# Two-layer trunk: gated feed-forward blocks with a delta-rule and state-space mixer

A Trainium2 kernel in Tile, and a series of changes to it. Each change is traced through the code, then its result is given.

Each layer runs a feed-forward block, a mixer and a second feed-forward block on 512 tokens of width 1024, with weights streamed by `nc.sync` into `raw` tiles and split into `hi` and `lo` parts, so that a product with them is three PE matmuls. Nearly all working tiles are 2 KiB-per-partition `ar` tiles from one arena of 71 slots, and transposes and small products use the four `bg` banks. The mixer traces its work through Python generators that take turns: `gen_pair` for two pairs of heads, `gen_s5` for four state-space chunks, and `main1` and `main2` for projections and outputs. `gen_prep` builds the state-space tables, largely on POOL and DVE, and stores them in a DRAM tile that `gen_s5` loads later. Tile derives the semaphores from the accesses of each tile, while `order`, `pin` and `prio` only steer the sequence of instructions.

## The inputs

The reference program's inputs, by name, type and shape:

~~~text
x: float32 [1, 512, 1024]
c: float32 [1, 1024]
w_mod: float32 [2, 1024, 9216]
b_mod: float32 [2, 9216]
ff1_norm_pre: float32 [2, 1024]
ff1_norm_post: float32 [2, 1024]
ff1_w_in: float32 [2, 1024, 5632]
ff1_w_out: float32 [2, 2816, 1024]
mix_norm_pre: float32 [2, 1024]
mix_norm_post: float32 [2, 1024]
mix_w_in: float32 [2, 1024, 2568]
conv_w: float32 [2, 4, 1536]
a_log: float32 [2, 4]
dt_bias: float32 [2, 4]
gdn_norm_w: float32 [2, 128]
s5_a_re: float32 [2, 32, 64]
s5_a_im: float32 [2, 32, 64]
s5_log_dt: float32 [2, 32]
s5_b_re: float32 [2, 32, 64, 16]
s5_b_im: float32 [2, 32, 64, 16]
s5_c_re: float32 [2, 32, 16, 64]
s5_c_im: float32 [2, 32, 16, 64]
s5_d: float32 [2, 32, 16]
s5_w_glu: float32 [2, 512, 512]
mix_w_out: float32 [2, 1024, 1024]
ff2_norm_pre: float32 [2, 1024]
ff2_norm_post: float32 [2, 1024]
ff2_w_in: float32 [2, 1024, 5632]
ff2_w_out: float32 [2, 2816, 1024]
~~~

## The kernel

This version passes the check below. Parts that the changes do not touch are left out, as marked.

~~~python
from contextlib import ExitStack, nullcontext
import concourse.bass as bass
import concourse.tile as tile
from concourse import mybir
from concourse._compat import with_exitstack
F32 = mybir.dt.float32
F32R = mybir.dt.float32r
I32 = mybir.dt.int32
AF = mybir.ActivationFunctionType
ALU = mybir.AluOpType
PSUM = bass.MemoryType.PSUM
DRAM = bass.MemoryType.DRAM
P = 128
T = 512
HT = 256
KD = 8
NF = 22
PASSES = ((0, 7), (7, 14), (14, 22))
UFF = 2 * NF + NF
UMIX = 20 + 2 + 8
ULAYER = 2 * UFF + UMIX
EPS = 1e-6
ROUND = 12582912.0
MASKED = -1048576.0
BASE = 16
NSLOT = 71
NHALF = 3
NSMALL = {1: 12, 2: 16, 4: 16, 8: 13, 16: 6, 128: 11}
V_NORM = 0
V_BMOD = 48
V_CONV = 120
V_GNW = 168
V_DTB = 169
V_ALOG = 185
NVEC = 201
S_ARE, S_AIM, S_LDT = 0, 16, 32
S_BRE, S_BIM, S_CRE, S_CIM, S_D2 = 0, 64, 128, 192, 256
C_ID, C_ONE, C_TRI, C_SUF, C_NEG = 0, 128, 256, 384, 512
C_BD = 640
C_BS = 672
C_LV = 704
ORDER = "2u3"
C_GM = 736
C_E = C_GM + 2
NCST = C_E + BASE
@with_exitstack
def trunk(ctx: ExitStack, tc: tile.TileContext, x_d, c, wmod, wun, vecs, wab, s5p, cst_d, out, depth=2):
    nc = tc.nc
    PE, ACT, DVE, POOL = nc.tensor, nc.scalar, nc.vector, nc.gpsimd
    const = ctx.enter_context(tc.tile_pool(name="const", bufs=1))
    big = ctx.enter_context(tc.tile_pool(name="big", bufs=1))
    vec_p = ctx.enter_context(tc.tile_pool(name="vec", bufs=2))
    ar_p = ctx.enter_context(tc.tile_pool(name="arena", bufs=NSLOT))
    hf_p = ctx.enter_context(tc.tile_pool(name="half", bufs=NHALF))
    raw_p = ctx.enter_context(tc.tile_pool(name="raw", bufs=4))
    sm_p = ctx.enter_context(tc.tile_pool(name="small", bufs=4))
    pw_p = ctx.enter_context(tc.tile_pool(name="prep", bufs=1))
    ps_mm = ctx.enter_context(tc.tile_pool(name="psmm", bufs=4, space=PSUM))
    ps_bg = ctx.enter_context(tc.tile_pool(name="psbg", bufs=4, space=PSUM))
    dr_p = ctx.enter_context(tc.tile_pool(name="dram", bufs=1, space=DRAM))
    def slot(name, dt=F32):
        return ar_p.tile([P, T], dt, tag="ar", name=name)
    def small(n, name):
        return sm_p.tile([P, n], F32, tag=f"s{n}", name=name, bufs=NSMALL[n])
    def mmps(name):
        return ps_mm.tile([P, T], F32, tag="mm", name=name)
    def bgps(name):
        return ps_bg.tile([P, T], F32, tag="bg", name=name)
    def q4(t):
        return t.rearrange("p (c i) -> p c i", c=4)
    def col(t, n):
        return t.rearrange("p (a b) -> p a b", b=1).to_broadcast([P, t.shape[1], n])
    def rep(t, n):
        return t.rearrange("p (a b) -> p a b", a=1).to_broadcast([P, n, t.shape[1]])
    x = big.tile([P, 4, 1024], F32, name="x")
    scr = big.tile([P, T], F32, name="scr")
    cst = const.tile([P, NCST], F32, name="cst")
# ... lines 78 to 87 left out
    cb = const.tile([P, 1024], F32, name="cb")
    identr = const.tile([P, P], F32R, name="identr")
    sufr = const.tile([P, P], F32R, name="sufr")
    negr = const.tile([P, P], F32R, name="negr")
    def rest():
        behind(nc.scalar.dma_start(out=cst[:, 2 * P:], in_=cst_d[:, 2 * P:]))
        POOL.tensor_copy(identr, ident)
        POOL.tensor_copy(sufr, suf)
        POOL.tensor_copy(negr, cst[:, C_NEG:C_NEG + P])
    after = {}
    def behind(i):
        if "act" in after:
            order(i, after["act"])
        return i
    def order(i, j):
        tc.add_manual_dep(i.ins, j.ins.name, mybir.DependencyInfo(
            mybir.DependencyClass.NoSync, mybir.DependencyReason.DATA), reason="off the critical path")
    first = {}
    junk = const.tile([P, P], F32, name="junk")
# ... lines 107 to 109 left out
    def load_vec(l):
        vec[l] = vec_p.tile([P, NVEC], F32, tag="vec", name=f"vec{l}")
        behind(nc.scalar.dma_start(out=vec[l], in_=vecs[l]))
        mod[l] = vec_p.tile([P, 72], F32, tag="mod", name=f"mod{l}")
    def gen_mod(l, tiles):
        for n in tiles:
            w = raw_p.tile([P, 1024], F32, tag="raw", name=f"wm{l}_{n}")
            nc.sync.dma_start(out=w, in_=wmod[l, n])
            m = small(1, f"ma{l}_{n}")
            DVE.scalar_tensor_tensor(w, w, 1.0, cb, op0=ALU.mult, op1=ALU.mult, accum_out=m)
            DVE.tensor_tensor(mod[l][:, n:n + 1], m, vec[l][:, V_BMOD + n:V_BMOD + n + 1], op=ALU.add)
            yield
    def modvec(l, i):
        return mod[l][:, 8 * i:8 * i + 8]
    def scale_pre(l, s):
        A = vec_p.tile([P, 8], F32, tag="A", name=f"A{l}_{s}")
        DVE.scalar_tensor_tensor(A, modvec(l, 3 * s + 1), 1.0, vec[l][:, V_NORM + 16 * s:V_NORM + 16 * s + 8],
                                 op0=ALU.add, op1=ALU.mult)
        DVE.tensor_scalar(A, A, 32.0, None, op0=ALU.mult)
        return A
    def scale_post(l, s):
        G = vec_p.tile([P, 8], F32, tag="G", name=f"G{l}_{s}")
# ... lines 132 to 135 left out
        gt = pw_p.tile([P, P], F32, tag="gt", name=f"Gt{l}_{s}")
        DVE.tensor_copy(gt[0:8], ps[0:8, 0:P])
        d = dr_p.tile([1, 1024], F32, tag="grow", name=f"Gd{l}_{s}", bufs=2)
# ... lines 139 to 144 left out
    def prio(n):
        return tc.high_priority(n) if n else nullcontext()
    def traced():
        return nc.cur_bb.bb.instructions
    def pin(start, engines):
        last = {}
        for i in traced()[start:]:
            if i.engine in engines:
                if i.engine in last:
                    tc.add_manual_dep(i, last[i.engine].name, mybir.DependencyInfo(
                        mybir.DependencyClass.NoSync, mybir.DependencyReason.DATA), reason="program order")
                last[i.engine] = i
    def spread(units, **gens):
        bg.extend([g, n / units, 0.0] for g, n in gens.values())
    def tick():
        for e in list(bg):
            e[2] += e[1]
            while e[2] >= 1:
                e[2] -= 1
                if next(e[0], bg) is bg:
                    bg.remove(e)
                    break
    def drain():
        while bg:
            for e in list(bg):
                if next(e[0], bg) is bg:
                    bg.remove(e)
    class Weights:
        def __init__(self):
            self.i = self.p = 0
            self.q = {}
            self.late = []
        def load(self):
            l, n = divmod(self.p, ULAYER)
            raw = raw_p.tile([P, 1024], F32, tag="raw", name=f"w{l}_{n}")
            nc.sync.dma_start(out=raw, in_=wun[l, n])
            self.p += 1
            return raw
        def high(self, raw, nm):
            hi = [slot(f"wh{nm}_{j}", F32R) for j in range(2)]
            for j in range(2):
                ACT.copy(hi[j], raw[:, j * T:j * T + T])
            return hi
        def low(self, raw, hi, nm):
            lo = [slot(f"wl{nm}_{j}", F32R) for j in range(2)]
            for j in range(2):
                n = nm % ULAYER - UFF
                e = POOL if 16 <= n < 26 else DVE
                e.tensor_tensor(lo[j], raw[:, j * T:j * T + T], hi[j].bitcast(F32), op=ALU.subtract)
            return lo
        def prep(self):
            nm = self.p
            raw = self.load()
            hi = self.high(raw, nm)
            self.q[nm] = (hi, self.low(raw, hi, nm))
        def prefetch(self, n, defer=0):
            for i in range(n):
                if self.p < depth * ULAYER:
                    if i < n - defer:
                        self.prep()
                    else:
                        nm = self.p
                        raw = self.load()
                        self.late.append((raw, self.high(raw, nm), nm))
        def lows(self):
            for raw, hi, nm in self.late:
                self.q[nm] = (hi, self.low(raw, hi, nm))
            self.late.clear()
        def get(self, look):
            self.lows()
            while self.p < min(depth * ULAYER, self.i + 1 + look):
                self.prep()
            self.i += 1
            return self.q.pop(self.i - 1)
    W = Weights()
    def mm3(ps, w, j, h, sl, start, stop):
        hi, lo = [t[j // 4][:, j % 4 * P:j % 4 * P + P] for t in w]
        PE.matmul(ps, hi, h[0][:, sl], start=start, stop=False)
        PE.matmul(ps, hi, h[1][:, sl], start=False, stop=False)
        mark["pe"] = PE.matmul(ps, lo, h[0][:, sl], start=False, stop=stop)
    def mmo(ps, w, g, tg, start, stop):
        hi, lo = w
        gh, gl = [t[:, tg * P:tg * P + P] for t in g]
        PE.matmul(ps, gh, hi, start=start, stop=False)
        PE.matmul(ps, gh, lo, start=False, stop=False)
        mark["pe"] = PE.matmul(ps, gl, hi, start=False, stop=stop)
# ... lines 231 to 244 left out
    HALF = (slice(0, HT), slice(HT, T))
    FULL = slice(0, T)
    def half(name):
        return hf_p.tile([P, HT], F32, tag="hf", name=name)
    def warm(n):
        for _ in range(n):
            PE.matmul(first["spare"], ones, cst[:, :2 * P], start=True, stop=True)
    def new_h(name):
        return [(slot(f"{name}h{k}", F32R), slot(f"{name}l{k}", F32R)) for k in range(KD)]
    class Out:
        def __init__(self, l, s, name, part):
            self.name = name
            self.G = scale_post(l, s)
            self.last = l == depth - 1 and s == 2
            self.part = part
            self.r, self.y = {}, {}
            self.n = {}
            self.next = (l, s + 1) if s < 2 else (l + 1, 0)
            self.h = None
# ... lines 264 to 303 left out
        def norm(self, s, name):
            v = small(1, name + "v")
            DVE.tensor_scalar(v, s[:, 0:1], s[:, 1:2], 1024 * EPS, op0=ALU.add, op1=ALU.add)
            return rsqrt(v, name)
        def turn(self, i, hp, w0, w1):
            start = mark["n"]
            def upto(n):
                while mark["n"] < start + n:
                    yield
            if self.h is None:
                l, s = self.next
                self.A, self.sh = scale_pre(l, s), modvec(l, 3 * s)
                self.h = new_h(self.name + "h")
            banks = {}
            for j, w in enumerate((w0, w1)):
                yield from upto(w)
                tg = 2 * i + j
                for k in range(KD):
                    b, c = divmod(k, 2)
                    if b not in banks:
                        banks[b] = bgps(f"{self.name}t{i}{b}")
                    t = PE.transpose(banks[b][:, c * HT + j * P:c * HT + j * P + P],
                                     self.n[tg][k // 4][:, k % 4 * P:k % 4 * P + P], ident)
                    if k == 0:
                        order(t, mark["pe"])
                    if j and c:
                        with prio(hp):
                            self.evac(banks[b], b, i)
                    if k % 2:
                        yield
                del self.n[tg]
        def evac(self, bank, b, i):
            (p0, p1), ks = (bank[:, :HT], bank[:, HT:]), (2 * b, 2 * b + 1)
            (h0, l0), (h1, l1) = [[t[:, HALF[i]] for t in self.h[k]] for k in ks]
            A0, A1 = [self.A[:, k:k + 1] for k in ks]
            s0, s1 = [self.sh[:, k:k + 1] for k in ks]
            t0, t1 = [half(f"{self.name}t{i}{k}") for k in ks]
            DVE.tensor_scalar(t1, p1, A1, s1, op0=ALU.mult, op1=ALU.add)
            ACT.activation(h0, p0, AF.Identity, scale=A0, bias=s0)
            DVE.scalar_tensor_tensor(t0, p0, A0, h0.bitcast(F32), op0=ALU.mult, op1=ALU.subtract)
            ACT.copy(h1, t1)
            DVE.tensor_tensor(l1, t1, h1.bitcast(F32), op=ALU.subtract)
            ACT.activation(l0, t0, AF.Identity, bias=s0)
    side = []
    mark = {"n": 0}
    def step():
        mark["n"] += 1
        while side:
            try:
                next(side[0])
                break
            except StopIteration:
                side.pop(0)
    def flush():
        while side:
            step()
    def finish(o, i):
        if i == 0:
            W.prefetch(6 if o.part else 6, 0 if o.part else 2)
        else:
            W.prefetch(2 if o.part else 2)
        if not o.last:
            if o.part:
                a = ((24,36) if i else (12, 24)) if o.next[1] else ((24,36) if i else (12, 24))
            else:
                a = (16,34) if i else (16, 26)
            side.append(o.turn(i, (200 if i else 400) if o.next[1] == 1 else (200 if i else 400), *a))
    def tail_ff(o, nk, gl):
        hold = {}
        for i in range(2):
            a, b = 2 * i, 2 * i + 1
            for dh, tg in ((0, a), (1, a), (0, b), (1, b)):
                ps = mmps(f"{o.name}d{tg}{dh}")
                for kk in range(nk):
                    u, j = divmod(dh * nk + kk, 2)
                    if u not in hold:
                        hold[u] = W.get(min(2, 7 - u))
                    mmo(ps, [t[j] for t in hold[u]], gl[kk], tg, kk == 0, kk == nk - 1)
                    step()
                o.add(tg, dh, ps, 400)
            flush()
            finish(o, i)
    def tail_mix(o, yk, pso, fin):
        def w(dh, n):
            u, j = divmod(dh * KD + n, 2)
            return [t[j] for t in hold_w[u]]
        while len(fin[0]) < 4:
            yield
        ACT.activation(junk[:, 0:1], junk[:, 0:1], AF.Silu)
        for tg in range(2):
            for dh in range(2):
# ... lines 395 to 412 left out
    KO = (4, 5, 6, 7, 0, 1, 2, 3)
    hold_w = {}
    LOOK = 3
    def ff(l, s, h):
        name = f"f{l}{s}"
        part = {}
        def getw(look=LOOK, ticks=True):
            w = W.get(look)
            if ticks:
                tick()
            return w
        def evac(j, sl, pg, pu, g):
            n = sl.stop - sl.start
            sg = (half if n == HT else slot)(f"{name}sg{j}")
            ACT.activation(sg, pg[:, :n], AF.Silu)
            DVE.tensor_tensor(sg, sg, pu[:, :n], op=ALU.mult)
            after["act"] = ACT.copy(g[0][:, sl], sg)
            DVE.tensor_tensor(g[1][:, sl], sg, g[0].bitcast(F32)[:, sl], op=ALU.subtract)
        g = {}
        def newg(j):
            g[j] = (slot(f"{name}gh{j}", F32R), slot(f"{name}gl{j}", F32R))
# ... lines 434 to 477 left out
                    def unit(kk):
                        u, j = divmod(dh * nk + kk, 2)
                        if u not in hold:
                            hold[u] = getw(ticks=dh == 1)
                        return [t[j] for t in hold[u]]
# ... lines 483 to 495 left out
    def gen_prep(l):
        sp = pw_p.tile([P, 48], F32, tag="sp", name=f"sp{l}")
        behind(nc.sync.dma_start(out=sp, in_=s5p[l, :, 0:48]))
        def tiny(nm):
            return pw_p.tile([P, 16], F32, tag="t" + nm, name=f"t{nm}{l}")
        def mul(o, a, b):
            DVE.tensor_tensor(o, a, b, op=ALU.mult)
        def add(o, a, b):
            DVE.tensor_tensor(o, a, b, op=ALU.add)
        def sub(o, a, b):
            DVE.tensor_tensor(o, a, b, op=ALU.subtract)
        def ts(o, a, s1, s2, o0, o1):
            DVE.tensor_scalar(o, a, s1, s2, op0=o0, op1=o1)
        t1, t2 = tiny("1"), tiny("2")
        def cm(nm, ar, ai, br, bi):
            orr, oi = tiny(nm + "r"), tiny(nm + "i")
            mul(t1, ar, br)
            mul(t2, ai, bi)
            sub(orr, t1, t2)
            mul(t1, ar, bi)
            mul(t2, ai, br)
            add(oi, t1, t2)
            return orr, oi
# ... lines 519 to 521 left out
        neg[l] = vec_p.tile([P, 16], F32, tag="neg", name=f"neg{l}")
# ... lines 523 to 559 left out
        r4 = vec_p.tile([P, 16], F32, tag="r4", name=f"r4{l}")
# ... lines 561 to 581 left out
        for i in range(6):
            en.append(cm(f"e{8 << i}", *en[-1], *en[-1]))
            yield
        if l == 0:
            s5d["t"] = dr_p.tile([4, P, 7 * T], F32, tag="s5d", name="s5d")
        dram = s5d["t"]
        gm = cst[:, C_GM:C_GM + 2]
        def pmul(o, a, b):
            POOL.tensor_tensor(o, a, b, op=ALU.mult)
        if l == 0:
            zero = slot("zero")
            POOL.memset(zero, 0.0)
            for ch in range(4):
                behind(nc.sync.dma_start(out=dram[ch, :, 0:5 * T].rearrange("p (i n) -> p i n", i=5),
                                         in_=rep(zero, 5)))
                yield
            zero = None
        def params(ch):
            t = pw_p.tile([P, 384], F32, tag="bc", name=f"pr{l}{ch}bc")
            behind(nc.sync.dma_start(out=t, in_=s5p[l, :, 48 + 384 * ch:432 + 384 * ch]))
            return t
        def close(ch, nm, w, c, er, ei, c0r, c0n, dd, qg, diag):
            wr, wi, cr, cn = w[:, 0:256], w[:, 256:512], c[:, 0:256], c[:, 256:512]
            for i, v in enumerate((cr, cn)):
                diag(2 + i, lambda g: v.rearrange("p (q n) -> p q n", q=4)[64 * g:64 * g + 64])
            nc.sync.dma_start(out=dram[ch, :, 5 * T:6 * T], in_=er)
            nc.sync.dma_start(out=dram[ch, :, 6 * T:7 * T], in_=ei)
            yield
            mb = [slot(nm + f"m{i}") for i in range(2)]
            for i, v in enumerate((wr, wi)):
                ps = bgps(nm + f"mb{i}")
                for q in range(4):
                    PE.transpose(q4(ps)[0:64, q], v[:, 64 * q:64 * q + 64], ident)
                ACT.copy(mb[i][0:64], ps[0:64])
            ps = bgps(nm + "g")
            for q in range(4):
                o, sq = ps[0:64, 32 * q:32 * q + 32], slice(64 * q, 64 * q + 64)
                PE.matmul(o, wr[:, sq], c0r[:, 32 * q:32 * q + 32], start=True, stop=False)
                PE.matmul(o, wi[:, sq], c0n[:, 32 * q:32 * q + 32], start=False, stop=True)
            gs = pw_p.tile([P, P], F32, tag="gs", name=nm + "gs")
            gq = lambda v: v.rearrange("p (g q h) -> p q g h", q=4, g=2)
            ACT.copy(gq(gs[0:32]), qg(ps[0:32, 0:P]))
            DVE.tensor_tensor(gq(gs[32:64]), qg(ps[32:64, 0:P]), qg(dd[32:64]), op=ALU.add)
            yield
            for i in range(2):
                diag(i, lambda g: mb[i][0:64].rearrange("p (q g n) -> p q g n", q=4, g=2)[:, :, g])
            for t in range(4):
                for g in range(2):
                    o = 4 * T + P * t + 64 * g
                    nc.sync.dma_start(out=dram[ch, 64 * g:64 * g + 16 * t + 16, o:o + 64],
                                               in_=gs[48 - 16 * t:64, 64 * g:64 * g + 64])
            yield
        bc = params(0)
        rest = None
        for ch in range(4):
            qs = slice(4 * ch, 4 * ch + 4)
            def a2(v):
                return col(v[:, qs], 16)
            def q3(v):
                return v.rearrange("p (q h) -> p q h", h=16)
            def part_h(off):
                return q3(bc[:, off:off + 64])
            def at(v, t):
                return v.rearrange("p (q t h) -> p t q h", q=4, t=4)[:, t]
            def gmask(o, v):
                pmul(o.rearrange("p (q g h) -> p q g h", q=4, g=2),
                     v.rearrange("p q (a h) -> p q a h", a=1).to_broadcast([P, 4, 2, 16]),
                     gm.rearrange("p (a g b) -> p a g b", a=1, b=1).to_broadcast([P, 4, 2, 16]))
            def diag(i, src, ch=ch):
                for g in range(2):
                    v = dram[ch, 64 * g:64 * g + 64, i * T:i * T + T].rearrange("p (q g n) -> p q g n", q=4, g=2)
                    nc.sync.dma_start(out=v[:, :, g], in_=src(g))
            nm = f"pr{l}{ch}"
            h1 = q3(pw_p.tile([P, 64], F32, tag="k1", name=nm + "k1"))
            h2 = q3(pw_p.tile([P, 64], F32, tag="k2", name=nm + "k2"))
            def step(o_r, o_i, i_r, i_i, m_r, m_i):
                pmul(h1, i_r, m_r)
                pmul(h2, i_i, m_i)
                POOL.tensor_tensor(o_r, h1, h2, op=ALU.subtract)
                pmul(h1, i_r, m_i)
                pmul(h2, i_i, m_r)
                POOL.tensor_tensor(o_i, h1, h2, op=ALU.add)
# ... lines 664 to 673 left out
            c0r = pw_p.tile([P, P], F32, tag="c0r", name=nm + "c0r")
            c0n = pw_p.tile([P, P], F32, tag="c0n", name=nm + "c0n")
            cin = q3(pw_p.tile([P, 64], F32, tag="cin", name=nm + "cin"))
# ... lines 677 to 690 left out
            for t in range(4):
                i_r, i_i = (part_h(S_CRE), cin) if t == 0 else (at(cr, t - 1), at(cn, t - 1))
                step(at(cr, t), at(cn, t), i_r, i_i, a2(a1r), a2(nai))
                yield
                if t == 1 and ch < 3:
                    bc = params(ch + 1)
            er, ei = slot(nm + "er"), slot(nm + "ei")
            POOL.memset(q4(er)[:, :, 0:1], 1.0)
            POOL.memset(q4(ei)[:, :, 0:1], 0.0)
            y1, y2 = slot(nm + "y1"), slot(nm + "y2")
            for i in range(7):
# ... lines 702 to 704 left out
                b_r, b_i = col(en[i][0][:, qs], n), col(en[i][1][:, qs], n)
                lo_r, lo_i = q4(er)[:, :, 0:n], q4(ei)[:, :, 0:n]
                pmul(z1, lo_r, b_r)
                pmul(z2, lo_i, b_i)
                POOL.tensor_tensor(q4(er)[:, :, n:2 * n], z1, z2, op=ALU.subtract)
                pmul(z1, lo_r, b_i)
                pmul(z2, lo_i, b_r)
                POOL.tensor_tensor(q4(ei)[:, :, n:2 * n], z1, z2, op=ALU.add)
                if i > 3:
                    yield
            y1 = y2 = z1 = z2 = None
            rest = close(ch, nm, w, c, er, ei, c0r, c0n, dd, qg, diag)
            w = c = er = ei = wr = wi = cr = cn = c0r = c0n = dd = v = None
            yield
        for _ in range(4):
            yield
        yield from rest
    s5r, s5d, neg = {}, {}, {}
    NPREP = 15 + 4 * 19 + 4
    def gen_s5(l, utc, res, nm0, chunks):
        for ch in chunks:
            while utc[ch] is None:
                yield
            nm = f"{nm0}{ch}"
            def table(i):
                t = slot(nm + f"tb{i}")
                nc.sync.dma_start(out=t, in_=s5d["t"][ch, :, i * T:i * T + T])
                return t
            mbr, mbi, er, ei = table(0), table(1), table(5), table(6)
            ps = bgps(nm + "ut")
            for q in range(4):
                PE.transpose(q4(ps)[:, q], q4(utc[ch])[:, q], ident)
            U = slot(nm + "U")
            ACT.copy(U, ps)
            yield
            vr, vi = bgps(nm + "vr"), bgps(nm + "vi")
            for q in range(4):
                PE.matmul(q4(vr)[:, q], q4(mbr)[:, q], q4(U)[:, q], start=True, stop=True)
            for q in range(4):
                PE.matmul(q4(vi)[:, q], q4(mbi)[:, q], q4(U)[:, q], start=True, stop=True)
            t = [slot(nm + f"t{i}") for i in range(4)]
            DVE.tensor_tensor(t[0], er, vr, op=ALU.mult)
            DVE.tensor_tensor(t[3], ei, vr, op=ALU.mult)
            DVE.tensor_tensor(t[1], ei, vi, op=ALU.mult)
            DVE.tensor_tensor(t[2], er, vi, op=ALU.mult)
            yield
            DVE.tensor_tensor(t[0], t[0], t[1], op=ALU.add)
            POOL.tensor_tensor(t[2], t[2], t[3], op=ALU.subtract)
            yield
            wr, wi = t[1], t[3]
            for q in range(4):
                rr = s5r[l][:, 4 * ch + q:4 * ch + q + 1].to_broadcast([P, P])
                DVE.tensor_tensor_scan(q4(wr)[:, q], rr, q4(t[0])[:, q], 0.0, op0=ALU.mult, op1=ALU.add)
            for q in range(4):
                rr = s5r[l][:, 4 * ch + q:4 * ch + q + 1].to_broadcast([P, P])
                DVE.tensor_tensor_scan(q4(wi)[:, q], rr, q4(t[2])[:, q], 0.0, op0=ALU.mult, op1=ALU.add)
            yield
            cr, cn, dm = table(2), table(3), table(4).rearrange("p (t g q h) -> p q g t h", t=4, g=2, q=4)
            g = [t[0], t[2], slot(nm + "g2"), slot(nm + "g3")]
            DVE.tensor_tensor(g[0], er, wr, op=ALU.mult)
            DVE.tensor_tensor(g[1], ei, wi, op=ALU.mult)
            DVE.tensor_tensor(g[2], er, wi, op=ALU.mult)
            POOL.tensor_tensor(g[3], ei, wr, op=ALU.mult)
            yield
            sr, si = t[1], t[3]
            POOL.memset(q4(sr)[:, :, 0:1], 0.0)
            POOL.memset(q4(si)[:, :, 0:1], 0.0)
            DVE.tensor_tensor(q4(sr)[:, :, 1:], q4(g[0])[:, :, :P - 1], q4(g[1])[:, :, :P - 1], op=ALU.subtract)
            POOL.tensor_tensor(q4(si)[:, :, 1:], q4(g[2])[:, :, :P - 1], q4(g[3])[:, :, :P - 1], op=ALU.add)
            yield
            py = bgps(nm + "y")
            for q in range(4):
                PE.matmul(q4(py)[:, q], q4(U)[:, q], dm[:, q], start=True, stop=False)
                PE.matmul(q4(py)[:, q], q4(sr)[:, q], q4(cr)[:, q], start=False, stop=False)
                PE.matmul(q4(py)[:, q], q4(si)[:, q], q4(cn)[:, q], start=False, stop=True)
            ytc = slot(nm + "ytc")
            ACT.activation(ytc.rearrange("p (t a h) -> p a t h", t=4, a=8),
                           py.rearrange("p (a t h) -> p a t h", a=8, t=4), AF.Gelu_apprx_tanh)
            yield
            ps = bgps(nm + "yt")
            for t_ in range(4):
                PE.transpose(q4(ps)[:, t_], q4(ytc)[:, t_], ident)
            y, yh, yl = slot(nm + "yf"), slot(nm + "yh", F32R), slot(nm + "yl", F32R)
            ACT.copy(y.rearrange("p (c t) -> p t c", t=4), q4(ps))
            ACT.copy(yh, y)
            DVE.tensor_tensor(yl, y, yh.bitcast(F32), op=ALU.subtract)
            res[ch] = (y, yh, yl)
            yield
    def gen_decay(gates, decs, name, wait):
        beta, gh, gr, eg = gates
        trig = {}
        for a, b in ((0, 2), (2, 4)):
            for hd in range(a, b):
                hs = slice(4 * hd, 4 * hd + 4)
                trig[hd] = [slot(f"{name}h{hd}tg{i}", F32R) for i in range(2)]
                for o, i in zip(trig[hd], (gh, gr)):
                    POOL.tensor_tensor(q4(o), rep(tri, 4), col(i[:, hs], P), op=ALU.mult)
            yield
            for hd in range(a, b):
                pg = bgps(f"{name}h{hd}pg")
                PE.matmul(pg, sufr, trig[hd][0], start=True, stop=False)
                PE.matmul(pg, sufr, trig[hd][1], start=False, stop=False)
                PE.matmul(q4(pg), identr, rep(negr, 4), start=False, stop=True)
                dec = decs[hd] = slot(f"{name}h{hd}dec")
                e = ACT.activation(dec, pg, AF.Exp)
            for i in wait:
                order(i, e)
            wait.clear()
        wait.append(None)
    def gen_pair(l, pr, qkv, gates, decs, zs, yk, done, name):
        v = vec[l]
        beta, gh, gr, eg = gates
        hds = (2 * pr, 2 * pr + 1)
        nms = [f"{name}h{hd}" for hd in hds]
        nm = f"{name}g{pr}"
        js = slice(8 * pr, 8 * pr + 8)
        q, k, vv, kt, dec = [[None, None] for _ in range(5)]
        TWO = range(2)
        def e8(t, n):
            return t.rearrange("p (j n) -> p j n", j=8)[:, :, 0:n] if n else t
        def tr(src, n):
            ps = bgps(n)
            for c in range(4):
                PE.transpose(q4(ps)[:, c], q4(src)[:, c], ident)
            return ps
        def mm4(n, a, b):
            ps = bgps(n)
            for c in range(4):
                PE.matmul(q4(ps)[:, c], q4(a)[:, c], q4(b)[:, c], start=True, stop=True)
            return ps
        ss = small(16, nm + "ss")
        for i in TWO:
            while (hds[i], 2) not in qkv:
                yield
            q[i], k[i], vv[i] = [qkv.pop((hds[i], n)) for n in range(3)]
            tk = tr(k[i], nms[i] + "tk")
            for c in range(4):
                ACT.activation(junk, q4(tk)[:, c], AF.Square, accum_out=ss[:, 8 + 4 * i + c:9 + 4 * i + c])
            kt[i] = slot(nms[i] + "kt")
            ACT.copy(kt[i], tk)
            tk = None
            yield
            tq = tr(q[i], nms[i] + "tq")
            for c in range(4):
                ACT.activation(junk, q4(tq)[:, c], AF.Square, accum_out=ss[:, 4 * i + c:4 * i + c + 1])
            tq = None
            yield
        while hds[1] not in decs:
            yield
        dec = [decs.pop(hd) for hd in hds]
        DVE.tensor_scalar(ss, ss, EPS, None, op0=ALU.add)
        s2 = small(8, nm + "s2")
        DVE.reciprocal(s2, ss[:, 8:16])
        DVE.tensor_tensor(s2, s2, beta[:, js], op=ALU.mult)
        yield
        U = [None, None]
        cu, cx = slot(nm + "cu"), slot(nm + "cx")
        ud, xc = [t.rearrange("p (j n) -> p j n", j=8) for t in (cu[:, :HT], cu[:, HT:])]
        xt, pe = [t.rearrange("p (j n) -> p j n", j=8) for t in (cx[:, :HT], cx[:, HT:])]
        for i in TWO:
            pu = mm4(nms[i] + "pu", k[i], k[i])
            U[i] = slot(nms[i] + "U")
            for c in range(4):
                ACT.activation(q4(U[i])[:, c], q4(pu)[:, c], AF.Copy, scale=s2[:, 4 * i + c:4 * i + c + 1])
            pu = None
            DVE.tensor_tensor(U[i], U[i], dec[i], op=ALU.mult)
            for g in range(4):
                gs = slice(32 * g, 32 * g + 32)
                ACT.copy(ud[gs, 4 * i:4 * i + 4], q4(U[i])[gs, :, gs])
        nb = 32 // BASE
        uc = small(8 * BASE, nm + "uc")
        DVE.tensor_tensor(pe, ud, rep(cst[:, C_BS:C_BS + 32], 8), op=ALU.mult)
        DVE.tensor_tensor(e8(uc, BASE), pe[:, :, 0:BASE], pe[:, :, BASE:32], op=ALU.add)
        yield
        at = [None, None]
        for i in TWO:
            pa = mm4(nms[i] + "pa", k[i], q[i])
            at[i] = slot(nms[i] + "at")
            DVE.tensor_tensor(at[i], pa, dec[i], op=ALU.mult)
            dec[i] = pa = None
        r16 = rsqrt(ss, nm + "r")
        ir, sq, sp = small(8, nm + "ir"), small(8, nm + "sq"), small(8, nm + "sp")
        DVE.tensor_tensor(ir, ss[:, 8:16], r16[:, 8:16], op=ALU.mult)
        DVE.tensor_scalar(sq, r16[:, 0:8], float(P) ** -0.5, None, op0=ALU.mult)
        DVE.scalar_tensor_tensor(sp, sq, 1.0 / P, sq, op0=ALU.mult, op1=ALU.mult)
        yield
        xb, xs = small(8 * BASE, nm + "xb"), small(8 * BASE, nm + "xs")
# ... lines 892 to 907 left out
        def bg8(n, w):
            return bgps(nm + n)[:, :8 * w].rearrange("p (j n) -> p j n", j=8)
# ... lines 910 to 946 left out
        Z = slot(nm + "Z")
        z8 = Z.rearrange("p (j n) -> p j n", j=8)
        ACT.copy(Z[H2[0]], pt[H2[0]].rearrange("p j n -> p (j n)"))
        X = [slot(n + "X") for n in nms]
# ... lines 951 to 977 left out
        U = Z = z8 = X4 = x4 = pp = px = pt = None
# ... lines 979 to 985 left out
        S = [None, None]
# ... lines 987 to 1054 left out
    def mixer(l, h):
        name = f"m{l}"
        v = vec[l]
        def conv(o, src, m, sl=FULL):
            a, b = sl.start, sl.stop
            w = [v[:, V_CONV + 4 * m + j:V_CONV + 4 * m + j + 1] for j in range(4)]
            ACT.activation(o[:, sl], src[:, sl], AF.Copy, scale=w[3])
            for s in (1, 2, 3):
                i = max(a, s)
                DVE.scalar_tensor_tensor(o[:, i:b], src[:, i - s:b - s], w[3 - s], o[:, i:b], op0=ALU.mult, op1=ALU.add)
            after["act"] = ACT.activation(o[:, sl], o[:, sl], AF.Silu)
            if m % 4 > 1 and None not in wait:
                wait.append(after["act"])
            return o
        wait = []
        wab_f = pw_p.tile([P, 64], F32, tag="wabf", name=name + "wabf")
        nc.sync.dma_start(out=wab_f, in_=wab[l])
        wab_r = pw_p.tile([P, 128], F32R, tag="gs", name=name + "wabr")
# ... lines 1073 to 1104 left out
        def gate(nm, n=16):
            return pw_p.tile([P, n], F32, tag="g" + nm, name=f"{name}g{nm}")
# ... lines 1107 to 1126 left out
        gh = pw_p.tile([P, 16], F32R, tag="ggh", name=name + "ggh")
# ... lines 1128 to 1140 left out
        decs = {}
        wait.clear()
        s5 = [gen_s5(l, utc, s5y, f"{name}s", range(i, 4, 3)) for i in range(3)]
        def main_u():
# ... lines 1145 to 1160 left out
        def main_qkv(hd):
            for i in range(3):
                w = W.get(3)
                ps = mmps(f"{name}p{hd}{i}")
                for k in range(KD):
                    mm3(ps, w, k, h[k], FULL, k == 0, k == KD - 1)
                    if k % 2:
                        yield
                qkv[hd, i] = conv(slot(f"{name}c{hd}{i}"), ps, 4 * i + hd)
        def main1():
            for i in ORDER:
                yield from main_u() if i == "u" else main_qkv(int(i))
        pso = {}
        def main2():
# ... lines 1175 to 1186 left out
            for d in range(4):
# ... lines 1188 to 1197 left out
                DVE.tensor_tensor(y, sg, s5y[d][0], op=ALU.mult)
                ACT.copy(yh, y)
                DVE.tensor_tensor(yl, y, yh.bitcast(F32), op=ALU.subtract)
                yk[4 + d] = (yh, yl)
            s5y.clear()
            while yk[0] is None or yk[1] is None:
                yield
            for dh in range(2):
# ... lines 1206 to 1217 left out
            yield from tail_mix(o, yk, pso, fin)
        o = Out(l, 1, name + "o", None)
        fin = (set(), set())
        mk = lambda pr: gen_pair(l, pr, qkv, gates, decs, zs, yk, fin, name)
        m1, m2 = main1(), main2()
        active = [gen_decay(gates, decs, name, wait), mk(0), *s5]
        m = m1
        started = 1
        done, acc = object(), 0.0
        while active or m is not None:
            for c in list(active):
                if next(c, done) is done:
                    active.remove(c)
            acc += (9,1,2)[0 if m is m1 else 1 if zs[3] is None else 2]
            while acc >= 1:
                acc -= 1
                if m is not None and next(m, done) is done:
                    m = m2 if m is m1 else None
            while started < 2 and (2 * started, 2) in qkv:
                active.append(mk(started))
                started += 1
        return o.h
    def startup_mod(k):
        w = {}
        for n in (8 + k, k):
            for j in range(2):
                w[n, j] = slot(f"wm{n}_{j}")
                nc.sync.dma_start(out=w[n, j], in_=wmod[0, n, :, j * T:j * T + T])
        return w
    def startup_dot(w, n, split, o):
        m = [small(1, f"ma{n}_{j}") for j in range(2)]
        for j in range(2):
            c = cb[:, j * T:j * T + T]
            if j < split:
                POOL.tensor_tensor(w[n, j], w[n, j], c, op=ALU.mult)
                ACT.activation(w[n, j], w[n, j], AF.Copy, accum_out=m[j])
            else:
                DVE.scalar_tensor_tensor(w[n, j], w[n, j], 1.0, c, op0=ALU.mult, op1=ALU.mult, accum_out=m[j])
        return lambda: DVE.tensor_scalar(o, m[0], m[1], vec[0][:, V_BMOD + n:V_BMOD + n + 1], op0=ALU.add, op1=ALU.add)
    def startup(h):
        here = len(traced())
        first["spare"] = bgps("spare")[:, :2 * P]
        load_vec(0)
        wm = {0: startup_mod(0)}
        raw = {0: W.load()}
        wm[1] = startup_mod(1)
        raw[1] = W.load()
        gain = small(8, "x0g")
        sums = small(8, "x0s").rearrange("p (t j) -> p t j", j=2)
        v = small(4, "x0v")
        xs = [slot(f"x0T{k}") for k in range(KD)]
        sq = slot("x0q")
        def xh(tg, j):
            return x[:, tg, j * T:j * T + T]
        def square(e, tg, j):
            o = sums[:, tg, j:j + 1]
            if e is DVE:
                DVE.scalar_tensor_tensor(sq, xh(tg, j), 1.0, xh(tg, j), op0=ALU.mult, op1=ALU.mult, accum_out=o)
            else:
                ACT.activation(scr, xh(tg, j), AF.Square, accum_out=o)
        def silu(i):
            ps = bgps(f"cb{i}")
            PE.matmul(ps, ones[0:1], crow[i][0:1], start=True, stop=True)
            ACT.activation(cb[:, i * T:i * T + T], ps, AF.Silu)
        banks = {}
        def turn(i, b):
            ps = banks[i, b] = bgps(f"x0t{i}{b}")
            for c in range(2):
                k = 2 * b + c
                for t in range(2):
                    PE.transpose(ps[:, c * HT + t * P:c * HT + t * P + P], x[:, 2 * i + t, k * P:k * P + P], ident)
        def copy(e, i, k):
            e(xs[k][:, HALF[i]], banks[i, k // 2][:, k % 2 * HT:k % 2 * HT + HT])
        ACT.activation(junk[:, 0:1], junk[:, 0:1], AF.Silu)
# ... lines 1292 to 1326 left out
        for k in range(KD):
            A = small(1, f"A0_{k}")
# ... lines 1329 to 1378 left out
def _cols(w, n):
    return w.reshape(-1, n, 128).transpose(0, 2, 1)
def pack(inp):
    import numpy as np
    f = {k: np.asarray(v) for k, v in inp.items()}
    L = f["w_mod"].shape[0]
# ... lines 1385 to 1388 left out
    def mt(w, m):
        return w[:, m * P:(m + 1) * P].reshape(KD, P, P).transpose(1, 0, 2).reshape(P, 1024)
    def tiles(w, order):
        t = [w[k * P:(k + 1) * P, d * P:(d + 1) * P] for d, k in order]
        return [np.concatenate(t[i:i + 8], axis=1) for i in range(0, len(t), 8)]
    def halves(w, order):
        t = [w[k * P:(k + 1) * P, d * T:(d + 1) * T] for d, k in order]
        return [np.concatenate(t[i:i + 2], axis=1) for i in range(0, len(t), 2)]
    def ffu(wi, wo, head=False):
        u = []
        if head:
            c = np.concatenate([wi[:, m * P:(m + 1) * P] for j in range(4) for m in (j, NF + j)], axis=1)
            u += tiles(c, [(m, k) for k in range(KD) for m in range(8)])
        for j0, j1 in PASSES:
            for j in range(4 if head and j0 == 0 else j0, j1):
                u += [mt(wi, j), mt(wi, NF + j)]
            u += halves(wo, [(d, k) for d in range(2) for k in range(j0, j1)])
        return u
# ... lines 1407 to 1449 left out
_ORDER = ["x", "c", "wmod", "wun", "vecs", "wab", "s5p", "cst"]
def kernel(**inputs):
# ... lines 1452 to 1457 left out
    for name in _ORDER:
        a = packed[name]
        arrays[f"in_{name}"] = a
        args.append(nc.dram_tensor(f"in_{name}", a.shape, mybir.dt.from_np(a.dtype), kind="ExternalInput").ap())
    args.append(nc.dram_tensor("out_0", (P, 4, 1024), F32, kind="ExternalOutput").ap())
# ... lines 1463 to 1468 left out
~~~

## The check

Each version is built for the chip and then run in the instruction-level simulator with its race detector on. The run must end, and the outputs must be finite and agree with the reference within bounds. A version can fail by a data race (a PSUM bank conflict among them), a semaphore race, a deadlock, NaN or inf, wrong values, a read of memory that it has not written, or a refusal by the build. The simulator fills memory that was never written with NaN and refuses most reads of bytes that still belong to an earlier tile. Tile gives a tile its slot at its first write; tiles of one tag take their slots in the order in which the code first writes them, while other ready work may be reordered; a deadlock over slots is found when the kernel is built.

## Change 1, to the kernel above

~~~diff
--- before.py
+++ after.py
@@ -818,7 +818,7 @@
         nms = [f"{name}h{hd}" for hd in hds]
         nm = f"{name}g{pr}"
         js = slice(8 * pr, 8 * pr + 8)
-        q, k, vv, kt, dec = [[None, None] for _ in range(5)]
+        q, k, vv, kt, kc, dec = [[None, None] for _ in range(6)]
         TWO = range(2)
         def e8(t, n):
             return t.rearrange("p (j n) -> p j n", j=8)[:, :, 0:n] if n else t
@@ -833,22 +833,34 @@
                 PE.matmul(q4(ps)[:, c], q4(a)[:, c], q4(b)[:, c], start=True, stop=True)
             return ps
         ss = small(16, nm + "ss")
+        norms = {}
         for i in TWO:
             while (hds[i], 2) not in qkv:
                 yield
             q[i], k[i], vv[i] = [qkv.pop((hds[i], n)) for n in range(3)]
+            for n, src in enumerate((q[i], k[i])):
+                sq = slot(f"{nms[i]}sq{n}")
+                ACT.activation(sq, src, AF.Square)
+                norms[n, i] = sq
+            sq = None
             tk = tr(k[i], nms[i] + "tk")
-            for c in range(4):
-                ACT.activation(junk, q4(tk)[:, c], AF.Square, accum_out=ss[:, 8 + 4 * i + c:9 + 4 * i + c])
-            kt[i] = slot(nms[i] + "kt")
-            ACT.copy(kt[i], tk)
-            tk = None
-            yield
-            tq = tr(q[i], nms[i] + "tq")
-            for c in range(4):
-                ACT.activation(junk, q4(tq)[:, c], AF.Square, accum_out=ss[:, 4 * i + c:4 * i + c + 1])
-            tq = None
-            yield
+            kt[i], kc[i] = slot(nms[i] + "kt"), slot(nms[i] + "kc")
+            hs = 4 * hds[i]
+            for t, o in ((kc[i], hs), (kt[i], 16 + hs)):
+                for c in range(4):
+                    ACT.activation(q4(t)[:, c], q4(tk)[:, c], AF.Copy, scale=eg[:, o + c:o + c + 1])
+            tk = t = None
+            yield
+        ps = bgps(nm + "ss")
+        for n in range(2):
+            for i in TWO:
+                for c in range(4):
+                    m = 8 * n + 4 * i + c
+                    PE.matmul(ps[:, m:m + P], q4(norms[n, i])[:, c], ones, start=True, stop=True)
+        norms.clear()
+        DVE.tensor_scalar(ss, ps[:, 0:16], EPS, None, op0=ALU.add)
+        ps = None
+        yield
         while hds[1] not in decs:
             yield
         dec = [decs.pop(hd) for hd in hds]
~~~

The change computes the sums of squares for `ss` by matmuls with `ones` and fills `kt` and a new `kc` with `eg`-scaled copies of `tk`. Two things are to be checked: whether the `ar` slots suffice with the squares and `kc` also held, and whether `kt`, scaled by columns of `eg` from `16 + hs`, holds what its later readers need.

Each head takes two `ar` slots for `sq`, so a pair holds four squares, and `kc` adds one tile a head beside `kt`. A square's reader is `PE.matmul(ps[:, m:m + P], ...)`, which needs one `bg` bank; `DVE.tensor_scalar` empties that bank into `ss`, a tile of another pool. Head 0's squares are held until head 1's are written; from then on, releasing the four asks for no further `ar` slot. Their sums are right too: m rises from 0 to 15, each matmul overwrites columns m to m + 127, and later ones leave column m alone.

In the kernel above, `ACT.copy(kt[i], tk)` leaves plain transposed keys in `kt`. The diff alters no line after `dec`, so the later readers are those written for plain keys. They now receive each token multiplied by `eg[:, o + c:o + c + 1]` with `o` equal to `16 + hs`. The norms cannot divide this out, because `ss`, and from it `s2` and `ir`, come from unscaled squares.

A second fault, the kept `DVE.tensor_scalar(ss, ss, EPS, None, op0=ALU.add)`, adds 1e-6 again, after `kt` is already filled. The gate factor in `kt` makes the output wrong.

Verdict: it gives wrong values.

Result: the version gave wrong values.

~~~text
output 0 (1, 512, 1024): relative error 9.940e-02 (under 2e-2 is asked for); farthest at (0, 384, 168): -1.202315330505371 for -4.419793128967285
~~~

## Change 2, to the kernel above

~~~diff
--- before.py
+++ after.py
@@ -189,7 +189,7 @@
             lo = [slot(f"wl{nm}_{j}", F32R) for j in range(2)]
             for j in range(2):
                 n = nm % ULAYER - UFF
-                e = POOL if 16 <= n < 26 else DVE
+                e = DVE
                 e.tensor_tensor(lo[j], raw[:, j * T:j * T + T], hi[j].bitcast(F32), op=ALU.subtract)
             return lo
         def prep(self):
@@ -364,10 +364,10 @@
             W.prefetch(2 if o.part else 2)
         if not o.last:
             if o.part:
-                a = ((24,36) if i else (12, 24)) if o.next[1] else ((24,36) if i else (12, 24))
+                a = (24, 36) if i else (14, 17)
             else:
                 a = (16,34) if i else (16, 26)
-            side.append(o.turn(i, (200 if i else 400) if o.next[1] == 1 else (200 if i else 400), *a))
+            side.append(o.turn(i, 200 if i else 600, *a))
     def tail_ff(o, nk, gl):
         hold = {}
         for i in range(2):
@@ -604,8 +604,8 @@
             wr, wi, cr, cn = w[:, 0:256], w[:, 256:512], c[:, 0:256], c[:, 256:512]
             for i, v in enumerate((cr, cn)):
                 diag(2 + i, lambda g: v.rearrange("p (q n) -> p q n", q=4)[64 * g:64 * g + 64])
-            nc.sync.dma_start(out=dram[ch, :, 5 * T:6 * T], in_=er)
-            nc.sync.dma_start(out=dram[ch, :, 6 * T:7 * T], in_=ei)
+            POOL.dma_start(out=dram[ch, :, 5 * T:6 * T], in_=er)
+            POOL.dma_start(out=dram[ch, :, 6 * T:7 * T], in_=ei)
             yield
             mb = [slot(nm + f"m{i}") for i in range(2)]
             for i, v in enumerate((wr, wi)):
~~~

The change runs every subtraction in `low` on DVE, alters the step counts and priorities given to `turn`, and issues the stores of `er` and `ei` from POOL. Two things are to be checked: whether the loads by `table(5)` and `table(6)` wait for the POOL stores to land, and whether the transposes in `turn` get their `self.n` tiles and `bg` banks without a circular wait.

`er` is written on POOL, by a memset of column 0 and seven doublings. `close` stores it to columns `5 * T:6 * T` of a DRAM tile, and `table(5)` loads those columns on `nc.sync`. Store and load name one tile, so Tile makes the load wait. The Trainium skill, "DMA: Bandwidth & Descriptors", states that a GpSimd-issued DMA posts +1 from all 16 engines, each after its data, and that only the full 16 means landed. The load follows the landing; `ei` and `table(6)` are the same pair.

`tail_ff` passes both halves of both token groups to `o.add` before `finish(o, i)` appends `turn`. With `(14, 17)`, `turn` traces two transposes a step, 14 to 21 steps after its start, inside the second half's 4 × 8 = 32 steps. It takes all four `bg` banks, and `step` advances only `side[0]`, so one turn holds them. `evac` frees them and needs `h` slots, which the second half's matmuls on `hold` and `gl` release; the first half has already taken all eight `hold` units, and these matmuls write `psmm` banks and read no transposed tile. `order(t, mark["pe"])` points back to a traced matmul, and priority 600 adds no wait. The waits run one way.

Verdict: it passes the check.

Result: the version passed the check.

## Change 3, on top of change 2

~~~diff
--- before.py
+++ after.py
@@ -189,7 +189,7 @@
             lo = [slot(f"wl{nm}_{j}", F32R) for j in range(2)]
             for j in range(2):
                 n = nm % ULAYER - UFF
-                e = DVE
+                e = POOL if 16 <= n < 26 else DVE
                 e.tensor_tensor(lo[j], raw[:, j * T:j * T + T], hi[j].bitcast(F32), op=ALU.subtract)
             return lo
         def prep(self):
@@ -720,7 +720,7 @@
             yield
         yield from rest
     s5r, s5d, neg = {}, {}, {}
-    NPREP = 15 + 4 * 19 + 4
+    NPREP = 95
     def gen_s5(l, utc, res, nm0, chunks):
         for ch in chunks:
             while utc[ch] is None:
~~~

The change returns the `low` subtractions of mixer units 16 to 25 to POOL and writes `NPREP` as the literal 95. Two things are to be checked: whether POOL's queue, which also issues the stores of `er` and `ei`, can run these subtractions without a circular wait over `ar` slots, and whether `NPREP` keeps the value by which `gen_prep` is paced.

A subtraction in `low` reads `raw`, loaded by `nc.sync`, and `hi`, copied by ACT, and writes one `lo` slot. The tile and its place in the traced order are those of the version it starts from; only the engine differs for units 16 to 25. `POOL.dma_start(out=dram[ch, :, 5 * T:6 * T], in_=er)` takes no `ar` slot and reads `er`, whose writers are earlier POOL instructions. Neither kind reads what the other writes.

The store does release the slots of `er` and `ei`, so a subtraction short of a slot could depend on it. Such a subtraction is not ready, whereas the store is, and ready work may be placed ahead on POOL. The loads by `table(5)` and `table(6)` wait on the store, whose own data wait points back to POOL's writes of `er`. No circle forms. Both engines subtract in fp32, so `lo` keeps its values.

The old expression is 15 + 4 * 19 + 4, which is 15 + 76 + 4 = 95, the literal now written. `spread` divides such a count by `units` and `tick` adds that quotient, so the pace of `gen_prep` is unchanged.

Verdict: it passes the check.

Result: the version passed the check.

## Change 4, to the kernel above

~~~diff
--- before.py
+++ after.py
@@ -770,7 +770,7 @@
             POOL.memset(q4(sr)[:, :, 0:1], 0.0)
             POOL.memset(q4(si)[:, :, 0:1], 0.0)
             DVE.tensor_tensor(q4(sr)[:, :, 1:], q4(g[0])[:, :, :P - 1], q4(g[1])[:, :, :P - 1], op=ALU.subtract)
-            POOL.tensor_tensor(q4(si)[:, :, 1:], q4(g[2])[:, :, :P - 1], q4(g[3])[:, :, :P - 1], op=ALU.add)
+            DVE.tensor_tensor(q4(si)[:, :, 1:], q4(g[2])[:, :, :P - 1], q4(g[3])[:, :, :P - 1], op=ALU.add)
             yield
             py = bgps(nm + "y")
             for q in range(4):
@@ -818,7 +818,7 @@
         nms = [f"{name}h{hd}" for hd in hds]
         nm = f"{name}g{pr}"
         js = slice(8 * pr, 8 * pr + 8)
-        q, k, vv, kt, dec = [[None, None] for _ in range(5)]
+        q, k, vv, kt, kc, dec = [[None, None] for _ in range(6)]
         TWO = range(2)
         def e8(t, n):
             return t.rearrange("p (j n) -> p j n", j=8)[:, :, 0:n] if n else t
@@ -833,26 +833,37 @@
                 PE.matmul(q4(ps)[:, c], q4(a)[:, c], q4(b)[:, c], start=True, stop=True)
             return ps
         ss = small(16, nm + "ss")
+        norms = {}
         for i in TWO:
             while (hds[i], 2) not in qkv:
                 yield
             q[i], k[i], vv[i] = [qkv.pop((hds[i], n)) for n in range(3)]
+            for n, src in enumerate((q[i], k[i])):
+                sq = slot(f"{nms[i]}sq{n}")
+                ACT.activation(sq, src, AF.Square)
+                norms[n, i] = sq
+            sq = None
             tk = tr(k[i], nms[i] + "tk")
-            for c in range(4):
-                ACT.activation(junk, q4(tk)[:, c], AF.Square, accum_out=ss[:, 8 + 4 * i + c:9 + 4 * i + c])
-            kt[i] = slot(nms[i] + "kt")
-            ACT.copy(kt[i], tk)
-            tk = None
-            yield
-            tq = tr(q[i], nms[i] + "tq")
-            for c in range(4):
-                ACT.activation(junk, q4(tq)[:, c], AF.Square, accum_out=ss[:, 4 * i + c:4 * i + c + 1])
-            tq = None
-            yield
+            kt[i], kc[i] = slot(nms[i] + "kt"), slot(nms[i] + "kc")
+            hs = 4 * hds[i]
+            for t, o in ((kc[i], hs), (kt[i], 16 + hs)):
+                for c in range(4):
+                    ACT.activation(q4(t)[:, c], q4(tk)[:, c], AF.Copy, scale=eg[:, o + c:o + c + 1])
+            tk = t = None
+            yield
+        ps = bgps(nm + "ss")
+        for n in range(2):
+            for i in TWO:
+                for c in range(4):
+                    m = 8 * n + 4 * i + c
+                    PE.matmul(ps[:, m:m + P], q4(norms[n, i])[:, c], ones, start=True, stop=True)
+        norms.clear()
+        DVE.tensor_scalar(ss, ps[:, 0:16], EPS, None, op0=ALU.add)
+        ps = None
+        yield
         while hds[1] not in decs:
             yield
         dec = [decs.pop(hd) for hd in hds]
-        DVE.tensor_scalar(ss, ss, EPS, None, op0=ALU.add)
         s2 = small(8, nm + "s2")
         DVE.reciprocal(s2, ss[:, 8:16])
         DVE.tensor_tensor(s2, s2, beta[:, js], op=ALU.mult)
~~~

The change computes `ss` with its `EPS` by matmuls with `ones`, fills `kt` and a new `kc` with `eg`-scaled copies of `tk`, and moves one `gen_s5` addition to DVE. Two things are to be checked: whether the `ar` slots suffice with the squares and `kc` also held, and whether the `eg`-scaled `kt` holds what its later readers need.

ACT writes `sq` from `q[i]` and `k[i]`, two `ar` tiles a head and four a pair; `kc` takes one more a head. All sixteen matmuls that read the squares stand before `norms.clear()`, write one `bg` bank, and are followed by `DVE.tensor_scalar(ss, ps[:, 0:16], EPS, None, op0=ALU.add)` into a tile of the small pool. Head 0's squares are held until head 1's are written; from then on nothing on that path waits for another `ar` slot. Column m holds its own sum, since later matmuls start at higher columns, and `EPS` is added once.

`kt[i]` was filled by `ACT.copy(kt[i], tk)`, without a gate. Now four ACT copies multiply chunk c by a column of `eg` from `16 + hs`. The rest of `gen_pair`, including whatever reads `kt`, is outside the hunk and stays as written for ungated keys. `r16` and `ir` derive from `ss`, the squares of ungated `k[i]`, so normalising leaves the factor in place. The kernel's list declaration had no `kc`, so those unchanged lines were not written for the list filled here.

The addition moved to DVE writes `si` from column 1 on, beside POOL's column 0, and is harmless. The extra gate in `kt` carries into the output as wrong values.

Verdict: it gives wrong values.

Result: the version gave wrong values.

~~~text
output 0 (1, 512, 1024): relative error 9.940e-02 (under 2e-2 is asked for); farthest at (0, 384, 168): -1.2023192644119263 for -4.419793128967285
~~~
